# Conditioned layer-norm trunk with pooling, state-space branches and final layer norm

A Trainium2 kernel in Tile, and a series of changes to it. Each change is traced through the code, then its result is given.

The kernel builds a list `steps`, and `run` walks it: each weight step is loaded into a raw buffer, split into a rounded high part and a remainder, and multiplied in three products per k-tile into `acc` tiles of PSUM. Generators queued with `bg`, `fast` and `quick` do the convolution, pooling, state-space and normalisation work between steps, sharing the banks `pT`, `pR` and `pY` through `lock`, while `flush` holds the step list until a condition is true. Results live in the 54 slots of `arena`, and some are parked in the DRAM tile `spill`. In the tail, each `turn` transposes four output tiles into one PSUM bank, `rank` adds the layer-norm offset there by accumulation, and `put` scales the bank and stores it. Semaphores between engines and the reuse of tile slots come from the framework's dependency tracking over instructions in program order.

## The inputs

The reference program's inputs, by name, type and shape:

~~~text
x_prompt: float32 [1, 256, 4096]
x_sample: float32 [1, 32, 4096]
state_pool: float32 [1, 1, 15, 2048]
state_conv: float32 [1, 1, 3, 8192]
state_ssm: float32 [1, 1, 96, 64, 128]
c_prompt: float32 [1, 4096]
c_sample: float32 [1, 4096]
w_ada: float32 [1, 4096, 12288]
b_ada: float32 [1, 12288]
w_in: float32 [1, 4096, 18528]
w_pool: float32 [1, 4, 512, 512]
pool_scale: float32 [1, 2048]
conv_w: float32 [1, 4, 8192]
conv_b: float32 [1, 8192]
dt_bias: float32 [1, 96]
a_log: float32 [1, 96]
d_skip: float32 [1, 96]
ssd_norm_w: float32 [1, 6144]
w_out: float32 [1, 8192, 4096]
ln_g: float32 [1, 4096]
ln_b: float32 [1, 4096]
~~~

## The kernel

This version passes the check below. Parts that the changes do not touch are left out, as marked.

~~~python
import math
from collections import deque
from contextlib import ExitStack
import concourse.bass as bass
import concourse.tile as tile
from concourse import mybir
from concourse._compat import with_exitstack
F32 = mybir.dt.float32
F32R = mybir.dt.float32r
AF = mybir.ActivationFunctionType
ALU = mybir.AluOpType
PSUM = bass.MemoryType.PSUM
DRAM = bass.MemoryType.DRAM
P = 128
D = 4096
KT = D // P
NP = 256
NS = 32
N = NP + NS
WINS = (2, 4, 8, 16)
HIST = 15
ALPHA = 2.0 ** 0.25
LN_EPS = 1e-5
RMS_EPS = 1e-5
COL_U = 0
COL_G = 2048
COL_Z = 4096
COL_X = 10240
COL_B = 16384
COL_C = 17408
COL_DT = 18432
NSLOT = 54
RS = 4
RA = 5
HB = 3
LB = 2
SLABS = [2, 2] + [4] * 7
WINDOW = 5
MAXST = 6
LIM = 2.2
C_ID = 0
C_CAUS = 128
C_SEL = 256
C_RATIO = 258
# ... lines 45 to 51 left out
C_REP = 640
# ... lines 53 to 75 left out
    def __init__(self, eng, cost, pace=None):
        self.eng, self.cost, self.pace, self.t = eng, cost, pace, 0.0
    def __getattr__(self, name):
        f = getattr(self.eng, name)
        def call(out, *a, **k):
            now = self.pace.t if self.pace else 0.0
            self.t = max(self.t, now) + self.cost(name, out, a, k)
            return f(out, *a, **k)
        return call
def _n(ap):
    n = 1
    for d in ap.shape[1:]:
        n *= d
    return n
def cost_v(name, out, a, k):
    if name == "dma_start":
        return 0.0
    n = _n(out)
    if name == "bn_stats":
        n = 512
    rate = {"reciprocal": 8.3, "tensor_copy": 0.6, "tensor_scalar": 0.7}.get(name, 1.04)
    return 0.12 + rate * n / 1000
def cost_s(name, out, a, k):
    if name == "dma_start":
        return 0.06
    c = 0.1 + 0.83 * _n(out) / 1000
    for x in ("scale", "bias"):
        if x in k and not isinstance(k[x], (int, float)):
            c += 0.093
    return c
def cost_t(name, out, a, k):
    n = _n(out)
    if name == "transpose":
        return max(n, 64) / 2400
    if a[0].dtype == F32R:
        return n / 2400
    return (4 * n / 2400) / (128 // max(32, out.shape[0]))
class Step:
    def __init__(self):
        self.kind = "w"
        self.nel = 1024
        self.pe = None
        self.pre = None
        self.after = None
        self.raw = None
        self.rawid = None
        self.custom = None
        self.hi = None
        self.lo = None
@with_exitstack
def trunk(ctx, tc, A):
    nc = tc.nc
    T = Paced(nc.tensor, cost_t)
    V = Paced(nc.vector, cost_v, T)
    S = Paced(nc.scalar, cost_s, T)
    G = nc.gpsimd
    cp = ctx.enter_context(tc.tile_pool(name="cp", bufs=1))
    dr = ctx.enter_context(tc.tile_pool(name="dr", bufs=1, space=DRAM))
    ps = ctx.enter_context(tc.tile_pool(name="ps", bufs=1, space=PSUM))
    ctx.enter_context(tc.manual_schedule())
    hH = cp.tile([P, KT, N], F32R, name="hH")
    hL = cp.tile([P, KT, N], F32R, name="hL")
    arena = cp.tile([P, NSLOT, N], F32, name="arena")
    ring = ctx.enter_context(tc.tile_pool(name="ring", bufs=1))
    rawS = ring.tile([P, RS, 1024], F32, name="rawS")
    cst = cp.tile([P, C1], F32, name="cst")
    prm = cp.tile([P, P], F32, name="prm")
    badaT = cp.tile([P, 96], F32, name="badaT")
    convT = cp.tile([P, 8, 64], F32, name="convT")
    spT = cp.tile([P, HIST, 16], F32, name="spT")
    cT = cp.tile([P, KT, 2], F32, name="cT")
    mod = cp.tile([P, 96, 2], F32, name="mod")
    stats = cp.tile([P, 3, 2], F32, name="stats")
    sc96 = cp.tile([96, 4], F32, name="sc96")
    spill = dr.tile([64, P, N], F32, name="spill")
    ada = ps.tile([P, 512], F32, name="ada")
# ... lines 152 to 154 left out
    def pbank(tag):
        return ps.tile([P, 512], F32, tag=tag, name=tag)
    free = deque(range(NSLOT))
    class Slot:
        def __init__(self, i):
            self.i = i
            self.ap = arena[:, i, :]
        def rel(self):
            free.append(self.i)
    pending = deque()
# ... lines 165 to 169 left out
        def __init__(self, g):
            self.g = g
            self.at = 0
        def go(self):
            if self.at > clock[0]:
                return False
            try:
                r = next(self.g)
            except StopIteration:
                return None
            if r == "w":
                return False
            self.at = clock[0] + (r or 1)
            return True
    def bg(g):
        pending.append(Gen(g))
    def fast(g):
        quick.append(Gen(g))
# ... lines 188 to 201 left out
    def flush(cond):
        n = 0
        while not cond():
            T.t += 0.5
            tick()
            n += 1
            assert n < 20000, "background work does not end"
    reserve = [0]
    def alloc():
        flush(lambda: len(free) > reserve[0])
        return Slot(free.popleft())
    def galloc():
        while not free:
            yield "w"
        return Slot(free.popleft())
    busy = set()
    def lock(tag):
        while tag in busy:
            yield "w"
        busy.add(tag)
    def unlock(tag):
        busy.discard(tag)
    tokens = {"xf": 1, "cv": 2, "xt": 2, "m": 3, "xe": 1}
    def take(t):
        while tokens[t] == 0:
            yield "w"
        tokens[t] -= 1
    def give(t):
        tokens[t] += 1
    steps = []
    state = {"load": 0}
    def split_hi(st):
        st.hi = ring.tile([P, 1024], F32R, tag="hi", bufs=HB, name="hi")
        S.copy(st.hi[:, 0:st.nel], st.raw[:, 0:st.nel])
    def split_lo(st):
        st.lo = ring.tile([P, 1024], F32R, tag="lo", bufs=LB, name="lo")
        n = st.nel
        V.tensor_tensor(st.lo[:, 0:n], st.raw[:, 0:n], st.hi[:, 0:n].bitcast(F32), ALU.subtract)
        raw_free(st)
    rawA_ids = set()
    def raw_free(st):
        if st.rawid in rawA_ids and state.get("noA"):
            return
        rawfree.append((st.rawid, st.raw))
    rawfree = deque((i, rawS[:, i, :]) for i in range(RS))
    def loads():
        while state["load"] < len(steps) and rawfree:
            st = steps[state["load"]]
            st.rawid, st.raw = rawfree.popleft()
            st.custom(st.raw)
            state["load"] += 1
    def run():
        for t, st in enumerate(steps):
            if st.pre:
                st.pre()
            if st.kind != "a" or not steady[0]:
                tick()
            loads()
            ahead = 0
            i = t
            while i < min(state["load"], t + 5) and ahead < HB:
                if steps[i].kind == "w":
                    if steps[i].hi is None:
                        split_hi(steps[i])
                    if steps[i].lo is None and ahead < LB:
                        split_lo(steps[i])
                    ahead += 1
                i += 1
            loads()
            T.t = max(T.t, 1.46 * t)
            st.pe(st)
            if st.kind != "w":
                raw_free(st)
            if st.after:
                st.after()
    class Block:
        def __init__(self, nm, M, nk, evac, mv):
            self.nm, self.M, self.nk, self.evac, self.mv = nm, M, nk, evac, mv
            self.acc = None
            self.i = 0
        def pe(self, st, kts, cols):
            if self.acc is None:
                self.acc = [ps.tile([P, N], F32, tag="acc", bufs=4, name="acc") for _ in range(self.nm)]
            n = len(kts)
            hi = st.hi[:, 0:n * cols].rearrange("p (k c) -> p k c", k=n)
            lo = st.lo[:, 0:n * cols].rearrange("p (k c) -> p k c", k=n)
            last = self.i + n == self.nk
            M = self.M
            for m in range(self.nm):
                o = self.acc[m][0:M, :]
                cs = slice(m * M, m * M + M)
                for j, kt in enumerate(kts):
                    xh, xl = self.mv(kt)
                    T.matmul(o, hi[:, j, cs], xh, start=(self.i + j == 0), stop=False)
                    T.matmul(o, hi[:, j, cs], xl, start=False, stop=False)
                    T.matmul(o, lo[:, j, cs], xh, start=False, stop=(last and j == n - 1))
            if last:
                for m in range(self.nm):
                    self.evac(m, self.acc[m])
            self.i += n
    def hmv(kt):
        return hH[:, kt % KT, :], hL[:, kt % KT, :]
    def w_src(w, r0, nk, c0, nc_):
        return w[r0:r0 + nk * P, c0:c0 + nc_].rearrange("(k p) c -> p k c", p=P)
    def w_steps(blk, w, kts, colsegs, mvkts=None, before=None):
        out = []
        cols = sum(n for _, n in colsegs)
        per = 1024 // cols if cols > 96 else 4
        for a in range(0, len(kts), per):
            kk = kts[a:a + per]
            st = Step()
            st.nel = len(kk) * cols
            src = [(c0, n) for c0, n in colsegs]
            def custom(raw, kk=kk, src=src, n=st.nel):
                v = raw[:, 0:n].rearrange("p (k c) -> p k c", k=len(kk))
                o = 0
                for c0, w_ in src:
                    nc.sync.dma_start(v[:, :, o:o + w_], w_src(w, kk[0] * P, len(kk), c0, w_))
                    o += w_
            st.custom = custom
            mk = kk if mvkts is None else mvkts[a:a + per]
            st.pe = lambda s, mk=mk: blk.pe(s, mk, cols)
            out.append(st)
        if before:
            out[0].pre = before
        return out
# ... lines 328 to 330 left out
    def ada_steps(part, k0, nk, done_cb):
        out = []
        wid = nk * P
        per = 1024 // wid
        for a in range(0, KT, per):
            st = Step()
            st.kind = "a"
            def custom(raw, a=a):
                nc.sync.dma_start(raw.rearrange("p (k c) -> p k c", k=per),
                                  w_src(wada, a * P, per, part * D + k0 * P, wid))
            st.custom = custom
            def pe(s, a=a):
                v = s.raw.rearrange("p (k c) -> p k c", k=per)
                for q in range(per):
                    kt = a + q
                    r = 32 * (kt % 4)
                    T.matmul(ada[r:r + 2, 0:wid], cT[:, kt, :], v[:, q, :],
                             start=(kt < 4), stop=(kt >= KT - 4), skip_group_check=True)
            st.pe = pe
            out.append(st)
        def finish():
            yield from lock("ev")
            ev = evp.tile([P, 512], F32, tag="ev", bufs=1, name="ev")
            S.copy(ev[:, 0:wid], ada[:, 0:wid])
            yield 2
            yield from lock("pR")
            pm = pbank("pR")
            for q in range(nk):
                T.matmul(pm[:, 2 * q:2 * q + 2], ev[:, q * P:(q + 1) * P], sel,
# ... lines 360 to 364 left out
            if part == 1:
                V.scalar_tensor_tensor(dst, src, 1.0, bb, ALU.add, ALU.add)
            else:
                V.tensor_tensor(dst, src, bb, ALU.add)
            unlock("pR")
            unlock("ev")
            done_cb()
        def after():
            flush(lambda: "ev" not in busy)
            g = Gen(finish())
            g.go()
            quick.insert(0, g)
        out[-1].after = after
        return out
    S.dma_start(cst, A["consts"][:, 0:C1])
    V.memset(ada, 0.0)
    with tc.tile_pool(name="ini", bufs=1) as ini:
        c2 = ini.tile([64, P], F32, name="c2")
        S.dma_start(c2[0:32, :], A["c_prompt"].rearrange("o (k c) -> (o k) c", c=P))
        S.dma_start(c2[32:64, :], A["c_sample"].rearrange("o (k c) -> (o k) c", c=P))
        p4 = ini.tile([P, P], F32, name="p4")
        S.dma_start(p4[0:48, :], A["ssd_norm_w"].rearrange("o (k c) -> (o k) c", c=P))
        S.dma_start(p4[48:64, :], A["pool_scale"].rearrange("o (k c) -> (o k) c", c=P))
        S.dma_start(p4[64:96, :], A["ln_g"].rearrange("o (k c) -> (o k) c", c=P))
        S.dma_start(p4[96:128, :], A["ln_b"].rearrange("o (k c) -> (o k) c", c=P))
        ba = ini.tile([96, P], F32, name="ba")
        S.dma_start(ba, A["b_ada"].rearrange("o (k c) -> (o k) c", c=P))
        cw = ini.tile([P, 2, P], F32, name="cw")
        S.dma_start(cw, A["conv_w"].rearrange("o r (t c) -> (o r t) c", c=P).rearrange("(a p) c -> p a c", p=P))
        cb = ini.tile([64, P], F32, name="cb")
        S.dma_start(cb, A["conv_b"].rearrange("o (t c) -> (o t) c", c=P))
        sv = ini.tile([96, 2, P], F32, name="sv")
        S.dma_start(sv, A["state_conv"].rearrange("o b r (t c) -> (o b r t) c", c=P).rearrange("(a p) c -> p a c", p=96))
        sp = ini.tile([120, 2, P], F32, name="sp")
        S.dma_start(sp, A["state_pool"].rearrange("o b r (t c) -> (o b r t) c", c=P).rearrange("(a p) c -> p a c", p=120))
        S.dma_start(sc96[:, 0:1], A["dt_bias"].rearrange("o h -> h o"))
        S.dma_start(sc96[:, 1:2], A["a_log"].rearrange("o h -> h o"))
        S.dma_start(sc96[:, 2:3], A["d_skip"].rearrange("o h -> h o"))
        pt = pbank("pT")
        T.transpose(pt[:, 0:64], c2, ident[0:64, 0:64])
        th = ini.tile([P, 64], F32, name="th")
        S.activation(th, pt[:, 0:64], AF.Tanh, scale=0.5)
        V.scalar_tensor_tensor(th, th, 1.0, pt[:, 0:64], ALU.add, ALU.mult)
        V.tensor_scalar(cT.rearrange("p k s -> p s k"), th.rearrange("p (s k) -> p s k", s=2), 0.5, None, ALU.mult)
        pt = pbank("pR")
        T.transpose(pt[:, 0:P], p4, ident)
        T.transpose(pt[:, P:P + 96], ba, ident[0:96, 0:96])
        V.tensor_copy(prm, pt[:, 0:P])
        V.tensor_copy(badaT, pt[:, P:P + 96])
        V.tensor_scalar(prm[:, 48:64], prm[:, 48:64], 0.5, None, ALU.mult)
        pt = pbank("pY")
        T.transpose(pt[:, 0:128], cw[:, 0, :], ident)
        T.transpose(pt[:, 128:256], cw[:, 1, :], ident)
        T.transpose(pt[:, 256:320], cb, ident[0:64, 0:64])
        T.transpose(pt[:, 320:416], sv[:, 0, :], ident[0:96, 0:96])
        T.transpose(pt[:, 416:512], sv[:, 1, :], ident[0:96, 0:96])
        cvf = convT.rearrange("p r t -> p (r t)")
        V.tensor_scalar(cvf[:, 0:320], pt[:, 0:320], 0.5, None, ALU.mult)
        V.tensor_copy(cvf[:, 320:512], pt[:, 320:512])
        pt = pbank("pT")
        T.transpose(pt[:, 0:120], sp[:, 0, :], ident[0:120, 0:120])
        T.transpose(pt[:, 120:240], sp[:, 1, :], ident[0:120, 0:120])
        V.tensor_copy(spT.rearrange("p r t -> p (r t)"), pt[:, 0:240])
    xsrc = [(A["x_prompt"][0, 0:128, :], 128), (A["x_prompt"][0, 128:256, :], 128), (A["x_sample"][0], 32)]
    phA = ExitStack()
    evp = ctx.enter_context(tc.tile_pool(name="evp", bufs=1))
    pa = phA.enter_context(tc.tile_pool(name="pa", bufs=1))
    bst = pa.tile([P, 3, 8, 6], F32, name="bst")
    for i, (src, rows) in enumerate(xsrc):
        for c in range(4):
            st = Step()
            st.kind = "x"
            def custom(raw, src=src, rows=rows, c=c):
                nc.sync.dma_start(raw[0:rows, :], src[:, c * 1024:(c + 1) * 1024])
            st.custom = custom
            def pe(s, i=i, rows=rows, c=c):
                for q in range(2):
                    V.bn_stats(bst[0:rows, i, 2 * c + q, :], s.raw[0:rows, q * 512:(q + 1) * 512])
            st.pe = pe
            steps.append(st)
    def ln_stats():
        tmp = pa.tile([P, 3, 4], F32, name="lnt")
        for i, (src, rows) in enumerate(xsrc):
            r = slice(0, rows)
            V.bn_aggr(stats[r, i, :], bst[r, i, :, :])
            v, q, y, w = (tmp[r, i, k:k + 1] for k in range(4))
            rs = stats[r, i, 1:2]
            V.tensor_scalar(v, rs, LN_EPS, None, ALU.add)
            S.activation(q, v, AF.Sqrt)
            V.reciprocal(y, q)
            V.tensor_tensor(w, y, y, ALU.mult)
            V.tensor_tensor(w, w, v, ALU.mult)
            V.tensor_scalar(w, w, -0.5, 1.5, ALU.mult, ALU.add)
            V.tensor_tensor(rs, y, w, ALU.mult)
    steps[-1].after = ln_stats
    rawA_tile = pa.tile([P, RA, 1024], F32, name="rawA")
    for i in range(RA):
        rawfree.append((100 + i, rawA_tile[:, i, :]))
        rawA_ids.add(100 + i)
    def h_slab(k0, nk):
        xc = pa.tile([P, 3, 512], F32, tag="xc", bufs=1, name="xc")
        for i, (src, rows) in enumerate(xsrc):
            nc.sync.dma_start(xc[0:rows, i, 0:nk * P], src[:, k0 * P:(k0 + nk) * P])
        yield
        for i, (src, rows) in enumerate(xsrc):
            a = xc[0:rows, i, 0:nk * P]
            V.tensor_scalar(a, a, stats[0:rows, i, 0:1], stats[0:rows, i, 1:2], ALU.subtract, ALU.mult)
        yield
        while not mod_done[0] >= k0 + nk:
            yield "w"
        for tg in ("pT", "pY"):
            yield from lock(tg)
        for q in range(nk):
# ... lines 478 to 482 left out
            ht = pa.tile([P, N], F32, tag="ht", bufs=2, name="ht")
# ... lines 484 to 494 left out
    data = {}
    def blk_u(g):
        return [("u", 4 * g + m) for m in range(4)], [(COL_U + 512 * g, 512)]
    def blk_g(g):
        return [("g", 4 * g + m) for m in range(4)], [(COL_G + 512 * g, 512)]
    def blk_x(p, i):
        return [("x", 12 * p + 4 * i + m) for m in range(4)], [(COL_X + 1536 * p + 512 * i, 512)]
    def blk_z(p, i):
        return [("z", 12 * p + 4 * i + m) for m in range(4)], [(COL_Z + 1536 * p + 512 * i, 512)]
    def blk_bc(p):
        return ([("b", 2 * p), ("b", 2 * p + 1), ("c", 2 * p), ("c", 2 * p + 1)],
                [(COL_B + 256 * p, 256), (COL_C + 256 * p, 256)])
    blk_dt = ([("dt", 0)], [(COL_DT, 96)])
    setA = [blk_u(0), blk_g(0), blk_u(1), blk_g(1), blk_u(2), blk_g(2), blk_dt, blk_bc(0),
            blk_x(0, 0), blk_x(0, 1), blk_x(0, 2), blk_z(0, 0), blk_z(0, 1), blk_z(0, 2)]
    afterA = []
    def mk_evacA(keys, s, M):
        def evac(m, acc):
            k = keys[m]
            if s == 0:
                data[k] = alloc()
                S.copy(data[k].ap[0:M, :], acc[0:M, :])
            else:
                d = data[k].ap[0:M, :]
                V.tensor_tensor(d, acc[0:M, :], d, ALU.add)
            if s == len(SLABS) - 1 and m == len(keys) - 1:
                afterA[0](keys)
        return evac
    LEAD = 6
    wstream, astream, need = [], [], []
    k0 = 0
    for s, nk in enumerate(SLABS):
        cnt = []
        def part_done(cnt=cnt, e=k0 + nk):
            cnt.append(1)
            if len(cnt) == 2:
                mod_done[0] = e
        SL = ada_steps(0, k0, nk, part_done) + ada_steps(1, k0, nk, part_done)
        def pre(k0=k0, nk=nk):
            bg(h_slab(k0, nk))
        SL[0].pre = pre
        astream += SL
        need.append((len(wstream), len(astream)))
        for bi, (keys, segs) in enumerate(setA):
            M = 96 if keys[0][0] == "dt" else 128
# ... lines 540 to 542 left out
                def before(e=k0 + nk):
                    flush(lambda: h_done[0] >= e)
            wstream += w_steps(blk, win, list(range(k0, k0 + nk)), segs, before=before)
        if s == len(SLABS) - 1:
            nlast = len(wstream) - need[-1][0]
        k0 += nk
    a = need[0][1]
    steps.extend(astream[:a])
    for i, w_ in enumerate(wstream):
        steps.append(w_)
        want = a
        for w0, a1 in need:
            if w0 > i:
                left = w0 - LEAD - i
                want = max(want, a1 if left <= 0 else a + math.ceil((a1 - a) / (left + 1)))
        steps.extend(astream[a:want])
        a = want
    lastA = [wstream[-nlast]]
    def noA():
        state["noA"] = True
        keep = [r for r in rawfree if r[0] not in rawA_ids]
        rawfree.clear()
        rawfree.extend(keep)
    st = steps[steps.index(lastA[0]) - 10]
    st.after = (lambda prev=st.after: (prev() if prev else None, noA()))
    sdp = identr = acH = acL = dtt = dec = S0 = S1 = rep = ones = plp = pkH = pkL = ssp = fdp = None
    def open_steady():
        nonlocal sdp, identr, acH, acL, dtt, dec, S0, S1, rep, ones, plp, pkH, pkL
        steady[0] = True
        flush(lambda: not quick and not active and not pending)
        phA.close()
        sdp = sdx.enter_context(tc.tile_pool(name="sdp", bufs=1))
        identr = sdp.tile([96, 96], F32R, name="identr")
        acH = sdp.tile([96, 320], F32R, name="acH")
        acL = sdp.tile([96, 320], F32R, name="acL")
        dtt = sdp.tile([P, 3, 96], F32, name="dtt")
        dec = sdp.tile([P, 3, 96], F32, name="dec")
        S0 = sdp.tile([P, 96, 10], F32, name="S0")
        S1 = sdp.tile([P, 96, 2], F32, name="S1")
        rep = sdp.tile([P, 2, 48], F32, name="rep")
        ones = sdp.tile([P, P], F32, name="ones")
        V.memset(ones, 1.0)
        S.copy(identr, ident[0:96, 0:96])
        plp = poolx.enter_context(tc.tile_pool(name="plp", bufs=1))
        pkH = plp.tile([P, 4, N], F32R, name="pkH")
        pkL = plp.tile([P, 4, N], F32R, name="pkL")
# ... lines 589 to 591 left out
    def mark(key, gen):
        yield from gen
        done[key] = True
    def outrows(keys, nrow, outs):
        yield from lock("pT")
        tl = sdp.tile([P, 8 * HIST], F32, tag="tl", bufs=1, name="tl")[:, 0:8 * nrow].rearrange("p (m s x) -> p m s x", m=4, s=2)
# ... lines 598 to 606 left out
        sg = evp.tile([P, 512], F32, tag="ev", bufs=1, name="ev")[0:2 * nrow, :]
# ... lines 608 to 614 left out
    def post_z(k):
        sl = data[k]
        yield from take("cv")
        th = sdp.tile([P, 291], F32, tag="acc", bufs=2, name="zth")
        S.activation(th[:, 0:N], sl.ap, AF.Tanh, scale=0.5)
        yield
        V.scalar_tensor_tensor(sl.ap, th[:, 0:N], 1.0, sl.ap, ALU.add, ALU.mult)
        give("cv")
        yield
    def post_conv(k, ct):
        sl = data[k]
        yield from take("cv")
        b = sdp.tile([P, 294], F32, tag="cbuf", bufs=2, name="cbuf")
# ... lines 628 to 632 left out
        a = sdp.tile([P, 291], F32, tag="acc", bufs=2, name="cacc")
# ... lines 634 to 665 left out
    def pool_rows(g):
        keys = [("u", 4 * g + m) for m in range(4)]
        yield from outrows(keys, HIST, [(0, 512, npp[:, 512 * g:512 * g + 512], nps[:, 512 * g:512 * g + 512])])
        done[("rows", g)] = True
    def pool_tile(g, m):
# ... lines 671 to 675 left out
        bufs = [plp.tile([P, 318], F32, tag="pb%d" % i, bufs=1, name="pb%d" % i) for i in range(3 if g else 2)]
# ... lines 677 to 698 left out
    def pool_group(g, put):
        for m in range(4):
            put(pool_tile(g, m))
        put(pool_rows(g))
        return
        yield
    def pool_evac(g):
        def evac(m, acc):
            ku, kg = ("u", 4 * g + m), ("g", 4 * g + m)
            j = 4 * g + m
            su, sg_ = data[ku], data[kg]
            V.scalar_tensor_tensor(su.ap, acc, prm[:, 48 + j:49 + j], sg_.ap, ALU.mult, ALU.mult)
            G.dma_start(spill[j], su.ap)
            su.rel()
            sg_.rel()
            done[("wp", g)] = m == 3
        return evac
    def dt_gen():
# ... lines 717 to 748 left out
        att = tp.tile([P, 3, 96], F32, tag="att", name="att")
# ... lines 750 to 806 left out
        rv = tp.tile([96, 2, 48], F32, tag="rv", name="rv")
# ... lines 808 to 820 left out
    def ssd_prep(g):
# ... lines 822 to 825 left out
        Gt = ssp.tile([P, 448], F32, tag="G", bufs=1, name="G")
        Bt = ssp.tile([P, 3, P], F32, tag="Bt", bufs=1, name="Bt")
# ... lines 828 to 853 left out
    def decay_pe(h):
        yield from lock("pR")
        pr = pbank("pR")
        w = identr[:, h:h + 1].to_broadcast([96, P])
        T.matmul(pr[:, 0:320], w, acH, start=True, stop=False)
        T.matmul(pr[:, 0:320], w, acL, start=False, stop=True)
        return pr
    def decay_exp(h, pr):
        yield from take("m")
        m = ssp.tile([P, 448], F32, tag="m", bufs=3, name="m")
# ... lines 864 to 873 left out
    def ssd_tile(j):
# ... lines 875 to 890 left out
        xd = ssp.tile([P, 3, P], F32, tag="xd", bufs=2, name="xd")
# ... lines 892 to 902 left out
        xe = ssp.tile([P, 3, P], F32, tag="xe", bufs=1, name="xe")
# ... lines 904 to 1004 left out
    def mk_evac(keys):
        def evac(m, acc):
            k = keys[m]
            data[k] = alloc()
            S.copy(data[k].ap, acc)
            if m == len(keys) - 1:
                if keys[0][0] == "u":
                    fast(pool_group(keys[0][1] // 4, fast))
                else:
                    fast(post_block(keys, fast))
        return evac
    def add_block(bl):
        keys, segs = bl
        blk = Block(len(keys), 128, KT, mk_evac(keys), hmv)
        return w_steps(blk, win, list(range(KT)), segs)
    def pkmv(kt):
        return pkH[:, kt, :], pkL[:, kt, :]
    def add_wp(g):
        blk = Block(4, 128, 4, pool_evac(g), pkmv)
        def before():
            flush(lambda: done.get(("pk", g)) == 4 and done.get(("rows", g)) and all(done.get(("g", 4 * g + m)) for m in range(4)))
        return w_steps(blk, A["w_pool"][0, g], [0, 1, 2, 3], [(0, 512)], before=before)
    gate = []
    for j in range(8):
        def gate_done():
            done["gate"] = done.get("gate", 0) + 1
        gate += ada_steps(2, 4 * j, 4, gate_done)
    def with_gate(ws, every):
        out = []
        for i, w_ in enumerate(ws):
            out.append(w_)
            if gate and i % every == every - 1:
                out.append(gate.pop(0))
        return out
    def start_post(keys):
        k = keys[0]
        if k[0] == "u":
            fast(pool_group(k[1] // 4, fast))
        elif k[0] == "g":
            fast(post_block(keys, fast))
        elif k[0] == "dt":
            bg(dt_gen())
        else:
            bg(post_block(keys, bg))
    afterA.append(start_post)
    lastA[0].pre = (lambda prev=lastA[0].pre: (prev(), open_steady()))
    last_ws = wstream[-nlast:]
    def insert_after(w_, new):
        i = steps.index(w_) + 1
        steps[i:i] = new
    insert_after(last_ws[12 + 1 + 2 + 1], add_wp(0))
    insert_after(last_ws[12 + 1 + 2 + 7], add_wp(1))
    ws = (add_block(blk_bc(1)) + add_wp(2) + add_block(blk_u(3)) + add_block(blk_g(3))
          + add_block(blk_x(1, 0)) + add_wp(3))
    steps.extend(with_gate(ws, 3))
    ssx = ExitStack()
    def open_ssd():
        nonlocal ssp
        flush(lambda: done.get(("wp", 3)) and done.get("dt"))
        poolx.close()
        ssp = ssx.enter_context(tc.tile_pool(name="ssp", bufs=1))
        reserve[0] = 4
        for p in range(4):
            queue_pair(p)
    def open_last():
        nonlocal fdp, ones
        flush(lambda: done.get(("s", 7)))
        ssx.close()
        sdx.close()
        fdp = ctx.enter_context(tc.tile_pool(name="fdp", bufs=1))
        ones = fdp.tile([P, P], F32, name="ones")
        V.memset(ones, 1.0)
        fs["gb"] = fdp.tile([6, D], F32R, name="gb")
        fs["lhs"] = fdp.tile([6, N], F32R, name="lhs")
        for nm in ("s", "c", "q"):
            fs[nm] = alloc().ap
        for j in range(2):
            xfb[j] = x_block(j)
        bg(gb_rows())
        for d in range(16):
            bg(prepare(d))
    def queue_pair(p):
        for g in (2 * p, 2 * p + 1):
            bg(ssd_prep(g))
            for q in range(6):
                bg(ssd_tile(6 * g + q))
            bg(ssd_fin(g))
    mload = {}
    def mix_load(kt):
        sl = alloc()
        flush(lambda: kt < 16 or done.get(("s", (kt - 16) // 6)))
        nc.sync.dma_start(sl.ap, spill[kt])
        mload[kt] = sl
    def mix_split(kt):
        sl = mload.pop(kt)
        q = kt % KT
        S.copy(hH[:, q, :], sl.ap)
        V.tensor_tensor(hL[:, q, :], sl.ap, hH[:, q, :].bitcast(F32), ALU.subtract)
        sl.rel()
    def reload_hooks(ws, base):
        LA = 3
        for i, st in enumerate(ws):
            def after(prev=st.after, i=i):
                if prev:
                    prev()
                for q in (range(2 * LA) if i == 0 else range(2 * i + 2 * LA - 2, min(KT, 2 * i + 2 * LA))):
                    mix_load(base + q)
                mix_split(base + 2 * i)
                mix_split(base + 2 * i + 1)
            st.after = after
    for p in range(1, 4):
        bl = ([blk_bc(p), blk_x(p, 0)] if p > 1 else []) + [blk_x(p, i) for i in (1, 2)] + [blk_z(p, i) for i in range(3)]
        ws = []
        for b in bl:
            ws += add_block(b)
        if p == 1:
            ws[0].pre = open_ssd
        if p == 3:
            reload_hooks(ws[-16:], 0)
        steps.extend(with_gate(ws, 3))
    o = {}
    def evac_o(hf, j):
        def evac(m, acc):
            d = 4 * j + m
            if hf == 0:
                o[d] = alloc()
                S.copy(o[d].ap, acc)
                return
            flush(lambda: done.get(("p", d)))
            sl = o[d].ap
            for c, q in ((slice(0, NP), 0), (slice(NP, N), 1)):
                V.scalar_tensor_tensor(sl[:, c], acc[:, c], mod[:, 64 + d, q:q + 1], sl[:, c], ALU.mult, ALU.add)
            if d < KT - 1:
                bg(gather(d))
        return evac
    def x_block(j):
        xc = fdp.tile([P, 3, 512], F32, tag="xf", bufs=2, name="xf")
        for i, (src, rows) in enumerate(xsrc):
            nc.sync.dma_start(xc[0:rows, i, :], src[:, j * 512:(j + 1) * 512])
        return xc
    fs = {}
    xfb = {}
    def gb_rows():
        t = yield from galloc()
        raw = t.ap[0:64, 0:P]
        nc.sync.dma_start(raw[0:32, :], A["ln_g"].rearrange("o (k c) -> (o k) c", c=P))
        nc.sync.dma_start(raw[32:64, :], A["ln_b"].rearrange("o (k c) -> (o k) c", c=P))
        u = yield from galloc()
        hl = u.ap[0:64, 0:2 * P].bitcast(F32R).rearrange("p (a c) -> p a c", a=2)
        yield 4
        S.copy(hl[:, 0, :], raw)
        V.tensor_tensor(hl[:, 1, :], raw, hl[:, 0, :].bitcast(F32), ALU.subtract)
        t.rel()
        yield
        for r in range(6):
            p = 32 * (r // 3)
            G.dma_start(fs["gb"][r:r + 1, :].rearrange("o (k c) -> o k c", c=P), hl[p:p + 32, (r % 3) % 2, :])
        u.rel()
        yield
    def prepare(d):
        j, m = divmod(d, 4)
        while done.get("gate", 0) < 8 or j not in xfb or (d >= 16 and not done.get("center")):
            yield "w"
        if d < 4:
            yield 5
        sl = o[d]
        S.activation(sl.ap[:, 0:NP], sl.ap[:, 0:NP], AF.Copy, scale=mod[:, 64 + d, 0:1])
        S.activation(sl.ap[:, NP:N], sl.ap[:, NP:N], AF.Copy, scale=mod[:, 64 + d, 1:2])
        tg = ("pT", "pR")[d % 2]
        yield from lock(tg)
        xc = xfb[j]
        pt = pbank(tg)
        T.transpose(pt[:, 0:128], xc[:, 0, m * P:(m + 1) * P], ident)
        T.transpose(pt[:, 128:256], xc[:, 1, m * P:(m + 1) * P], ident)
        T.transpose(pt[:, 256:288], xc[0:32, 2, m * P:(m + 1) * P], ident[0:32, 0:32])
        yield
        V.scalar_tensor_tensor(sl.ap, pt[:, 0:N], ALPHA, sl.ap, ALU.mult, ALU.add)
        unlock(tg)
        if d >= 16:
            V.tensor_tensor(sl.ap, sl.ap, fs["c"], ALU.subtract)
        done[("p", d)] = True
        done[("x4", j)] = done.get(("x4", j), 0) + 1
        if done[("x4", j)] == 4:
            del xfb[j]
            if j + 2 < 8:
                xfb[j + 2] = x_block(j + 2)
        yield
    def gather(d):
        sl = o[d]
        if d >= 16:
            while not done.get("center"):
                yield "w"
            yield from sums(d)
            return
        if d == 0:
            V.tensor_copy(fs["s"], sl.ap)
        else:
            while not done.get(("r", d - 1)):
                yield "w"
# ... lines 1204 to 1221 left out
    def center(d):
        V.tensor_tensor(o[d].ap, o[d].ap, fs["c"], ALU.subtract)
        yield from sums(d)
    def sums(d):
        sl = o[d]
        V.tensor_tensor(fs["s"], fs["s"], sl.ap, ALU.add)
        t = yield from galloc()
        S.activation(t.ap, sl.ap, AF.Square)
        yield
        V.tensor_tensor(fs["q"], fs["q"], t.ap, ALU.add)
        S.activation(sl.ap, sl.ap, AF.Copy, scale=prm[:, 64 + d:65 + d])
        t.rel()
        yield
    TOK = 96
    def add_sums(s_, q_):
        for n, (k, src) in enumerate(((0, s_[0]), (1, q_[0]), (0, s_[1]), (1, q_[1]))):
            for i in range(3):
                T.matmul(ada[0:TOK, 3 * k + i:3 * k + i + 1], src[:, i * TOK:(i + 1) * TOK], ones[:, 0:1],
                         start=n == 0 and i == 0, stop=n >= 2, skip_group_check=True)
    for hf in range(2):
        for j in range(8):
            kts = list(range(hf * KT, hf * KT + KT))
            ws = []
            if hf == 1 and j == 7:
                for m in range(4):
                    blk = Block(1, 128, KT, (lambda m_, acc, m=m: evac_o(1, 7)(m, acc)), hmv)
                    ws += w_steps(blk, wout, kts, [(512 * j + P * m, P)])
            else:
                blk = Block(4, 128, KT, evac_o(hf, j), hmv)
                ws = w_steps(blk, wout, kts, [(512 * j, 512)])
            if hf == 0 and j == 7:
                reload_hooks(ws, KT)
            if hf == 1 and j == 0:
                ws[0].pre = open_last
            steps.extend(with_gate(ws, 3))
    run()
    flush(lambda: not quick and not pending and not active)
    tmp = fdp.tile([TOK, 36], F32, name="tmp")
    hi = fdp.tile([TOK, 3, 2], F32R, name="hi")
    row = fdp.tile([TOK, 3, 6], F32, name="row")
    ms, v, sq, y, w, st = (tmp[:, c:c + n] for c, n in ((0, 6), (6, 3), (9, 3), (12, 3), (15, 3), (18, 6)))
    ns = st.rearrange("p (i k) -> p i k", k=2)
    nmu, sd = ns[:, :, 0], ns[:, :, 1]
    stage = [rawS[:, k // 2, 512 * (k % 2):512 * (k % 2) + 512] for k in range(2 * RS)]
    for _ in range(2):
        xc = fdp.tile([P, 3, 512], F32, tag="xf", bufs=2, name="xf")
        stage += [xc[:, i, :] for i in range(3)]
    yp, ys = A["y_prompt"][0], A["y_sample"][0]
    groups = [(i, j) for j in range(8) for i in range(3)]
    banks = ["acc", "acc", "acc", "acc", "pT", "pR"]
    gp = {}
    def turn(n):
        i, j = groups[n]
        tg = banks[n % 6]
        pt = gp[n] = ps.tile([P, 512], F32, tag=tg, bufs=4 if tg == "acc" else 1, name=tg)
        for m in range(4):
            T.matmul(pt[0:TOK, m * P:(m + 1) * P], o[4 * j + m].ap[:, i * TOK:(i + 1) * TOK], ident,
                     start=m == 0, stop=False, is_transpose=True, skip_group_check=True)
    last = o[KT - 1].ap
    lastq = alloc().ap
    S.activation(lastq, last, AF.Square)
    add_sums((fs["s"], last), (fs["q"], lastq))
    for n in range(6):
        turn(n)
    V.tensor_scalar(ms, ada[0:TOK, 0:6], 1.0 / D, None, ALU.mult)
    V.tensor_tensor(v, ms[:, 0:3], ms[:, 0:3], ALU.mult)
    V.scalar_tensor_tensor(v, ms[:, 3:6], LN_EPS, v, ALU.add, ALU.subtract)
    S.activation(sq, v, AF.Sqrt)
    V.tensor_scalar(nmu, ms[:, 0:3], -1.0, None, ALU.mult)
# ... lines 1291 to 1301 left out
    S.activation(last, last, AF.Copy, scale=prm[:, 64 + KT - 1:64 + KT])
    def rank(n):
        i, j = groups[n]
        T.matmul(gp[n][0:TOK, :], fs["lhs"][:, i * TOK:(i + 1) * TOK], fs["gb"][:, 512 * j:512 * j + 512],
                 start=False, stop=True, skip_group_check=True)
    def put(n):
        i, j = groups[n]
        pt = gp.pop(n)
        c = slice(512 * j, 512 * j + 512)
        sg = stage[n % len(stage)][0:TOK, :]
        if n % 2:
            S.activation(sg, pt[0:TOK, :], AF.Copy, scale=y[:, i:i + 1])
        else:
            V.tensor_scalar(sg, pt[0:TOK, :], y[:, i:i + 1], None, ALU.mult)
        if i < 2:
            nc.sync.dma_start(yp[i * TOK:(i + 1) * TOK, c], sg)
        else:
            nc.sync.dma_start(yp[192:256, c], sg[0:64, :])
            G.dma_start(ys[:, c], sg[64:96, :])
    pt = pbank("pY")
    for i in range(3):
        T.transpose(pt[0:6, i * TOK:(i + 1) * TOK], row[:, i, :], ident[0:TOK, 0:TOK])
    V.tensor_copy(fs["lhs"], pt[0:6, 0:N])
    for n in range(6):
        rank(n)
    for n in range(24):
        put(n)
        if n + 6 < 24:
            turn(n + 6)
            rank(n + 6)
_INS = ["x_prompt", "x_sample", "state_pool", "state_conv", "state_ssm", "c_prompt", "c_sample",
        "w_ada", "b_ada", "w_in", "w_pool", "pool_scale", "conv_w", "conv_b", "dt_bias", "a_log",
        "d_skip", "ssd_norm_w", "w_out", "ln_g", "ln_b"]
_OUTS = [("y_prompt", (1, 256, 4096)), ("y_sample", (1, 32, 4096)),
         ("new_pool_prompt", (1, 1, 15, 2048)), ("new_conv_prompt", (1, 1, 3, 8192)),
         ("new_ssm_prompt", (1, 1, 96, 64, 128)),
         ("new_pool_sample", (1, 1, 15, 2048)), ("new_conv_sample", (1, 1, 3, 8192)),
         ("new_ssm_sample", (1, 1, 96, 64, 128))]
def kernel(**inputs):
    import numpy as np
    import concourse.bacc as bacc
    from concourse.bass_utils import run_bass_kernel_spmd
    nc = bacc.Bacc("TRN2", target_bir_lowering=False, num_devices=1)
# ... lines 1345 to 1347 left out
    for n, a in feed.items():
        arrays[n] = a
        A[n] = nc.dram_tensor(n, a.shape, mybir.dt.from_np(a.dtype), kind="ExternalInput").ap()
    for n, shape in _OUTS:
        A[n] = nc.dram_tensor(n, shape, F32, kind="ExternalOutput").ap()
# ... lines 1353 to 1357 left out
~~~

## The check

Each version is built for the chip and then run in the instruction-level simulator with its race detector on. The run must end, and the outputs must be finite and agree with the reference within bounds. A version can fail by a data race (a PSUM bank conflict among them), a semaphore race, a deadlock, NaN or inf, wrong values, a read of memory that it has not written, or a refusal by the build. The simulator fills memory that was never written with NaN and refuses most reads of bytes that still belong to an earlier tile. Tile gives a tile its slot at its first write; tiles of one tag take their slots in the order in which the code first writes them, while other ready work may be reordered; a deadlock over slots is found when the kernel is built.

## Change 1, to the kernel above

~~~diff
--- before.py
+++ after.py
@@ -1268,12 +1268,15 @@
         stage += [xc[:, i, :] for i in range(3)]
     yp, ys = A["y_prompt"][0], A["y_sample"][0]
     groups = [(i, j) for j in range(8) for i in range(3)]
-    banks = ["acc", "acc", "acc", "acc", "pT", "pR"]
+    banks = ["acc", "acc", "acc", "acc", "pT", "pR", "ada"]
     gp = {}
     def turn(n):
         i, j = groups[n]
-        tg = banks[n % 6]
-        pt = gp[n] = ps.tile([P, 512], F32, tag=tg, bufs=4 if tg == "acc" else 1, name=tg)
+        tg = banks[n % 7]
+        if tg == "ada":
+            pt = gp[n] = ada
+        else:
+            pt = gp[n] = ps.tile([P, 512], F32, tag=tg, bufs=4 if tg == "acc" else 1, name=tg)
         for m in range(4):
             T.matmul(pt[0:TOK, m * P:(m + 1) * P], o[4 * j + m].ap[:, i * TOK:(i + 1) * TOK], ident,
                      start=m == 0, stop=False, is_transpose=True, skip_group_check=True)
~~~

The change adds the `ada` bank as a seventh entry of `banks`, so that `turn` cycles over seven banks while the closing loop still runs six groups ahead. Two things are to be checked: whether `ms` has taken the sums out of `ada` before `turn` writes a group there, and whether every bank's earlier group has gone through `put` before `turn` hands that bank out again.

`add_sums` leaves six columns of sums in `ada`, and `V.tensor_scalar(ms, ada[0:TOK, 0:6], 1.0 / D, None, ALU.mult)` reads them. The loop before that read calls `turn` for n = 0 to 5, which picks four `acc` slots, `pT` and `pR`. The entry "ada" first comes up at n = 6, in the closing loop after `put(0)`. That write follows the `ms` read on the same tile in program order, so the PE is made to wait for VectorE.

The m = 0 transpose there has `start` set. By the Trainium skill's page "PSUM — Partial Sum Buffer" this clears the bank's written-bits in the three quadrants of 96 partitions, so the old bits of columns 0 to 5 are gone. The other three transposes set the remaining columns, and `rank` adds onto all 512.

With seven entries, group n + 6 takes the place of group n − 1. `turn(n + 6)` follows `put(n)`, so `put(n - 1)` was issued a trip earlier. Groups 6, 13 and 20 share `ada`; group 7 takes the `acc` slot of group 0. Each bank has been read before it is rewritten.

Verdict: it passes the check.

Result: the version passed the check.

## Change 2, on top of change 1

~~~diff
--- before.py
+++ after.py
@@ -35,6 +35,10 @@
 HB = 3
 LB = 2
 SLABS = [2, 2] + [4] * 7
+LEAD = 4
+WPAT = [21, 41, 73, 105]
+GEV0 = 4
+GEV = 3
 WINDOW = 5
 MAXST = 6
 LIM = 2.2
@@ -336,11 +340,11 @@
             st = Step()
             st.kind = "a"
             def custom(raw, a=a):
-                nc.sync.dma_start(raw.rearrange("p (k c) -> p k c", k=per),
+                nc.sync.dma_start(raw[:, 0:per * wid].rearrange("p (k c) -> p k c", k=per),
                                   w_src(wada, a * P, per, part * D + k0 * P, wid))
             st.custom = custom
             def pe(s, a=a):
-                v = s.raw.rearrange("p (k c) -> p k c", k=per)
+                v = s.raw[:, 0:per * wid].rearrange("p (k c) -> p k c", k=per)
                 for q in range(per):
                     kt = a + q
                     r = 32 * (kt % 4)
@@ -505,7 +509,7 @@
         return ([("b", 2 * p), ("b", 2 * p + 1), ("c", 2 * p), ("c", 2 * p + 1)],
                 [(COL_B + 256 * p, 256), (COL_C + 256 * p, 256)])
     blk_dt = ([("dt", 0)], [(COL_DT, 96)])
-    setA = [blk_u(0), blk_g(0), blk_u(1), blk_g(1), blk_u(2), blk_g(2), blk_dt, blk_bc(0),
+    setA = [blk_u(0), blk_g(0), blk_u(1), blk_g(1), blk_u(2), blk_dt, blk_bc(0),
             blk_x(0, 0), blk_x(0, 1), blk_x(0, 2), blk_z(0, 0), blk_z(0, 1), blk_z(0, 2)]
     afterA = []
     def mk_evacA(keys, s, M):
@@ -520,7 +524,6 @@
             if s == len(SLABS) - 1 and m == len(keys) - 1:
                 afterA[0](keys)
         return evac
-    LEAD = 6
     wstream, astream, need = [], [], []
     k0 = 0
     for s, nk in enumerate(SLABS):
@@ -551,10 +554,9 @@
     for i, w_ in enumerate(wstream):
         steps.append(w_)
         want = a
-        for w0, a1 in need:
-            if w0 > i:
-                left = w0 - LEAD - i
-                want = max(want, a1 if left <= 0 else a + math.ceil((a1 - a) / (left + 1)))
+        for w0, a1 in [x for x in need if x[0] > i][:2]:
+            left = w0 - LEAD - i
+            want = max(want, a1 if left <= 0 else a + math.ceil((a1 - a) / (left + 1)))
         steps.extend(astream[a:want])
         a = want
     lastA = [wstream[-nlast]]
@@ -1049,14 +1051,12 @@
     afterA.append(start_post)
     lastA[0].pre = (lambda prev=lastA[0].pre: (prev(), open_steady()))
     last_ws = wstream[-nlast:]
-    def insert_after(w_, new):
-        i = steps.index(w_) + 1
-        steps[i:i] = new
-    insert_after(last_ws[12 + 1 + 2 + 1], add_wp(0))
-    insert_after(last_ws[12 + 1 + 2 + 7], add_wp(1))
-    ws = (add_block(blk_bc(1)) + add_wp(2) + add_block(blk_u(3)) + add_block(blk_g(3))
-          + add_block(blk_x(1, 0)) + add_wp(3))
-    steps.extend(with_gate(ws, 3))
+    ws = add_block(blk_bc(1)) + add_block(blk_g(2)) + add_block(blk_u(3)) + add_block(blk_g(3)) + add_block(blk_x(1, 0))
+    mids = last_ws + ws
+    steps.extend(with_gate(ws, GEV0))
+    for g, at in enumerate(WPAT):
+        i = steps.index(mids[at - 1]) + 1
+        steps[i:i] = add_wp(g)
     ssx = ExitStack()
     def open_ssd():
         nonlocal ssp
@@ -1074,8 +1074,8 @@
         fdp = ctx.enter_context(tc.tile_pool(name="fdp", bufs=1))
         ones = fdp.tile([P, P], F32, name="ones")
         V.memset(ones, 1.0)
-        fs["gb"] = fdp.tile([6, D], F32R, name="gb")
-        fs["lhs"] = fdp.tile([6, N], F32R, name="lhs")
+        fs["gb"] = fdp.tile([P, D], F32R, name="gb")
+        fs["lhs"] = fdp.tile([P, N], F32R, name="lhs")
         for nm in ("s", "c", "q"):
             fs[nm] = alloc().ap
         for j in range(2):
@@ -1121,7 +1121,7 @@
             ws[0].pre = open_ssd
         if p == 3:
             reload_hooks(ws[-16:], 0)
-        steps.extend(with_gate(ws, 3))
+        steps.extend(with_gate(ws, GEV0))
     o = {}
     def evac_o(hf, j):
         def evac(m, acc):
@@ -1150,6 +1150,13 @@
         nc.sync.dma_start(raw[0:32, :], A["ln_g"].rearrange("o (k c) -> (o k) c", c=P))
         nc.sync.dma_start(raw[32:64, :], A["ln_b"].rearrange("o (k c) -> (o k) c", c=P))
         u = yield from galloc()
+        z = yield from galloc()
+        V.memset(z.ap, 0.0)
+        S.copy(fs["lhs"], z.ap)
+        for c in range(0, D, 512):
+            S.copy(fs["gb"][:, c:c + 512].rearrange("p (a n) -> p a n", a=2), z.ap[:, 0:256].unsqueeze(1).to_broadcast([P, 2, 256]))
+            yield
+        z.rel()
         hl = u.ap[0:64, 0:2 * P].bitcast(F32R).rearrange("p (a c) -> p a c", a=2)
         yield 4
         S.copy(hl[:, 0, :], raw)
@@ -1233,11 +1240,11 @@
         t.rel()
         yield
     TOK = 96
-    def add_sums(s_, q_):
-        for n, (k, src) in enumerate(((0, s_[0]), (1, q_[0]), (0, s_[1]), (1, q_[1]))):
+    def add_sums(s_, q_, first):
+        for k, src in enumerate((s_, q_)):
             for i in range(3):
                 T.matmul(ada[0:TOK, 3 * k + i:3 * k + i + 1], src[:, i * TOK:(i + 1) * TOK], ones[:, 0:1],
-                         start=n == 0 and i == 0, stop=n >= 2, skip_group_check=True)
+                         start=first and k + i == 0, stop=not first, skip_group_check=True)
     for hf in range(2):
         for j in range(8):
             kts = list(range(hf * KT, hf * KT + KT))
@@ -1253,7 +1260,7 @@
                 reload_hooks(ws, KT)
             if hf == 1 and j == 0:
                 ws[0].pre = open_last
-            steps.extend(with_gate(ws, 3))
+            steps.extend(with_gate(ws, GEV))
     run()
     flush(lambda: not quick and not pending and not active)
     tmp = fdp.tile([TOK, 36], F32, name="tmp")
@@ -1283,8 +1290,10 @@
     last = o[KT - 1].ap
     lastq = alloc().ap
     S.activation(lastq, last, AF.Square)
-    add_sums((fs["s"], last), (fs["q"], lastq))
-    for n in range(6):
+    add_sums(fs["s"], fs["q"], True)
+    turn(0)
+    add_sums(last, lastq, False)
+    for n in range(1, 6):
         turn(n)
     V.tensor_scalar(ms, ada[0:TOK, 0:6], 1.0 / D, None, ALU.mult)
     V.tensor_tensor(v, ms[:, 0:3], ms[:, 0:3], ALU.mult)
@@ -1324,14 +1333,15 @@
     pt = pbank("pY")
     for i in range(3):
         T.transpose(pt[0:6, i * TOK:(i + 1) * TOK], row[:, i, :], ident[0:TOK, 0:TOK])
-    V.tensor_copy(fs["lhs"], pt[0:6, 0:N])
-    for n in range(6):
+    V.tensor_copy(fs["lhs"][0:6, :], pt[0:6, 0:N])
+    turn(6)
+    for n in range(7):
         rank(n)
     for n in range(24):
         put(n)
-        if n + 6 < 24:
-            turn(n + 6)
-            rank(n + 6)
+        if n + 7 < 24:
+            turn(n + 7)
+            rank(n + 7)
 _INS = ["x_prompt", "x_sample", "state_pool", "state_conv", "state_ssm", "c_prompt", "c_sample",
         "w_ada", "b_ada", "w_in", "w_pool", "pool_scale", "conv_w", "conv_b", "dt_bias", "a_log",
         "d_skip", "ssd_norm_w", "w_out", "ln_g", "ln_b"]
~~~

The change re-spaces the weight, gate and `add_wp` steps, moves `blk_g(2)` later, widens `gb` and `lhs` to 128 zeroed partitions, and keeps seven output groups in flight. Two things are to be checked: whether each `before` in `add_wp` waits only on work issued ahead of its `WPAT` position, and whether partitions 6 to 127 of `gb` and `lhs` are zero when `rank` contracts them.

In the last slab a 512-column block has two steps and `blk_dt` one, so the thirteen blocks of `setA` give 25 steps. Groups 0 and 1 end their u and g blocks at 2, 4, 6 and 8, `blk_u(2)` ends at 10 and `blk_z(0, 0)` at 21. The blocks of `ws` have 16 steps each, ending at 41, 57 (`blk_g(2)`), 73 (`blk_u(3)`), 89 (`blk_g(3)`) and 105. `WPAT` puts the groups after 21, 41, 73 and 105, while the later block of each pair ended at 4, 8, 57 and 89. All four positions are block ends, where `evac` has emptied the four `acc` tiles, so `Block(4, ...)` finds its slots.

`gb_rows` copies zeros over the whole of `lhs` and, in eight pieces of 512, over all 4096 columns of `gb`. Later writes touch only rows 0 to 5: six `G.dma_start` calls and `V.tensor_copy(fs["lhs"][0:6, :], pt[0:6, 0:N])`. Dependency tracking keeps these overlapping writes in order, so rows 6 to 127 contribute zero.

`turn(n + 7)` takes the bank that `put(n)` has just read, and `turn(6)` follows the `ms` read of `ada`.

Verdict: it passes the check.

Result: the version passed the check.

## Change 3, on top of change 2

~~~diff
--- before.py
+++ after.py
@@ -382,34 +382,38 @@
         return out
     S.dma_start(cst, A["consts"][:, 0:C1])
     V.memset(ada, 0.0)
-    with tc.tile_pool(name="ini", bufs=1) as ini:
-        c2 = ini.tile([64, P], F32, name="c2")
-        S.dma_start(c2[0:32, :], A["c_prompt"].rearrange("o (k c) -> (o k) c", c=P))
-        S.dma_start(c2[32:64, :], A["c_sample"].rearrange("o (k c) -> (o k) c", c=P))
-        p4 = ini.tile([P, P], F32, name="p4")
-        S.dma_start(p4[0:48, :], A["ssd_norm_w"].rearrange("o (k c) -> (o k) c", c=P))
-        S.dma_start(p4[48:64, :], A["pool_scale"].rearrange("o (k c) -> (o k) c", c=P))
-        S.dma_start(p4[64:96, :], A["ln_g"].rearrange("o (k c) -> (o k) c", c=P))
-        S.dma_start(p4[96:128, :], A["ln_b"].rearrange("o (k c) -> (o k) c", c=P))
-        ba = ini.tile([96, P], F32, name="ba")
-        S.dma_start(ba, A["b_ada"].rearrange("o (k c) -> (o k) c", c=P))
-        cw = ini.tile([P, 2, P], F32, name="cw")
-        S.dma_start(cw, A["conv_w"].rearrange("o r (t c) -> (o r t) c", c=P).rearrange("(a p) c -> p a c", p=P))
-        cb = ini.tile([64, P], F32, name="cb")
-        S.dma_start(cb, A["conv_b"].rearrange("o (t c) -> (o t) c", c=P))
-        sv = ini.tile([96, 2, P], F32, name="sv")
-        S.dma_start(sv, A["state_conv"].rearrange("o b r (t c) -> (o b r t) c", c=P).rearrange("(a p) c -> p a c", p=96))
-        sp = ini.tile([120, 2, P], F32, name="sp")
-        S.dma_start(sp, A["state_pool"].rearrange("o b r (t c) -> (o b r t) c", c=P).rearrange("(a p) c -> p a c", p=120))
-        S.dma_start(sc96[:, 0:1], A["dt_bias"].rearrange("o h -> h o"))
-        S.dma_start(sc96[:, 1:2], A["a_log"].rearrange("o h -> h o"))
-        S.dma_start(sc96[:, 2:3], A["d_skip"].rearrange("o h -> h o"))
-        pt = pbank("pT")
-        T.transpose(pt[:, 0:64], c2, ident[0:64, 0:64])
-        th = ini.tile([P, 64], F32, name="th")
-        S.activation(th, pt[:, 0:64], AF.Tanh, scale=0.5)
-        V.scalar_tensor_tensor(th, th, 1.0, pt[:, 0:64], ALU.add, ALU.mult)
-        V.tensor_scalar(cT.rearrange("p k s -> p s k"), th.rearrange("p (s k) -> p s k", s=2), 0.5, None, ALU.mult)
+    inis = []
+    def ini(rows, n):
+        inis.append(Slot(free.popleft()))
+        return inis[-1].ap[0:rows, 0:n]
+    c2 = ini(64, P)
+    S.dma_start(c2[0:32, :], A["c_prompt"].rearrange("o (k c) -> (o k) c", c=P))
+    S.dma_start(c2[32:64, :], A["c_sample"].rearrange("o (k c) -> (o k) c", c=P))
+    p4 = ini(P, P)
+    S.dma_start(p4[0:48, :], A["ssd_norm_w"].rearrange("o (k c) -> (o k) c", c=P))
+    S.dma_start(p4[48:64, :], A["pool_scale"].rearrange("o (k c) -> (o k) c", c=P))
+    S.dma_start(p4[64:96, :], A["ln_g"].rearrange("o (k c) -> (o k) c", c=P))
+    S.dma_start(p4[96:128, :], A["ln_b"].rearrange("o (k c) -> (o k) c", c=P))
+    ba = ini(96, P)
+    S.dma_start(ba, A["b_ada"].rearrange("o (k c) -> (o k) c", c=P))
+    cw = ini(P, 2 * P).rearrange("p (a c) -> p a c", a=2)
+    S.dma_start(cw, A["conv_w"].rearrange("o r (t c) -> (o r t) c", c=P).rearrange("(a p) c -> p a c", p=P))
+    cb = ini(64, P)
+    S.dma_start(cb, A["conv_b"].rearrange("o (t c) -> (o t) c", c=P))
+    sv = ini(96, 2 * P).rearrange("p (a c) -> p a c", a=2)
+    S.dma_start(sv, A["state_conv"].rearrange("o b r (t c) -> (o b r t) c", c=P).rearrange("(a p) c -> p a c", p=96))
+    sp = ini(120, 2 * P).rearrange("p (a c) -> p a c", a=2)
+    S.dma_start(sp, A["state_pool"].rearrange("o b r (t c) -> (o b r t) c", c=P).rearrange("(a p) c -> p a c", p=120))
+    S.dma_start(sc96[:, 0:1], A["dt_bias"].rearrange("o h -> h o"))
+    S.dma_start(sc96[:, 1:2], A["a_log"].rearrange("o h -> h o"))
+    S.dma_start(sc96[:, 2:3], A["d_skip"].rearrange("o h -> h o"))
+    pt = pbank("pT")
+    T.transpose(pt[:, 0:64], c2, ident[0:64, 0:64])
+    th = ini(P, 64)
+    S.activation(th, pt[:, 0:64], AF.Tanh, scale=0.5)
+    V.scalar_tensor_tensor(th, th, 1.0, pt[:, 0:64], ALU.add, ALU.mult)
+    V.tensor_scalar(cT.rearrange("p k s -> p s k"), th.rearrange("p (s k) -> p s k", s=2), 0.5, None, ALU.mult)
+    def params():
         pt = pbank("pR")
         T.transpose(pt[:, 0:P], p4, ident)
         T.transpose(pt[:, P:P + 96], ba, ident[0:96, 0:96])
@@ -429,6 +433,8 @@
         T.transpose(pt[:, 0:120], sp[:, 0, :], ident[0:120, 0:120])
         T.transpose(pt[:, 120:240], sp[:, 1, :], ident[0:120, 0:120])
         V.tensor_copy(spT.rearrange("p r t -> p (r t)"), pt[:, 0:240])
+        for sl in inis:
+            sl.rel()
     xsrc = [(A["x_prompt"][0, 0:128, :], 128), (A["x_prompt"][0, 128:256, :], 128), (A["x_sample"][0], 32)]
     phA = ExitStack()
     evp = ctx.enter_context(tc.tile_pool(name="evp", bufs=1))
@@ -460,7 +466,10 @@
             V.tensor_tensor(w, w, v, ALU.mult)
             V.tensor_scalar(w, w, -0.5, 1.5, ALU.mult, ALU.add)
             V.tensor_tensor(rs, y, w, ALU.mult)
-    steps[-1].after = ln_stats
+    def x_done():
+        ln_stats()
+        params()
+    steps[-1].after = x_done
     rawA_tile = pa.tile([P, RA, 1024], F32, name="rawA")
     for i in range(RA):
         rawfree.append((100 + i, rawA_tile[:, i, :]))
~~~

The change stages the start-up parameters in `arena` slots instead of the `ini` pool, and defers most of their transposes to `params`, called after the last x step. Two things are to be checked: whether `prm`, `badaT`, `convT` and `spT` are written before their first readers, and whether nothing else holds `pR`, `pY` or `pT` when `params` uses them without `lock`.

The twelve x steps stand first in `steps`, and `x_done` is the `after` of the twelfth. Its `params` writes `prm`, `badaT`, `convT` and `spT`. The code that uses parameters runs after these steps, for example `finish` from an ada step's `after`, convolution and pooling from `start_post`, `pool_evac` from an `add_wp` step. `cT`, which the ada matmuls read, is still computed before `run()`. The eight staging slots are popped from `free` before any `alloc` and released after their last read is issued; later writers of those `arena` bytes are ordered behind the reads.

`lock` is called only inside generators, and generators enter through `bg`, `fast` or `quick.insert`. The printed calls sit in `SL[0].pre`, in block evacuations, in ada `after` hooks and in the later `open_` and queue functions, all attached to steps past the twelfth. An x step's `pe` issues only `V.bn_stats`. So `busy` is empty when `params` runs. Its `pT` tile waits for the readers of the first `pT` tile, both already issued, and each bank is copied out by VectorE inside `params`.

Verdict: it passes the check.

Result: the version passed the check.

## Change 4, to the kernel above

~~~diff
--- before.py
+++ after.py
@@ -1275,8 +1275,9 @@
         tg = banks[n % 6]
         pt = gp[n] = ps.tile([P, 512], F32, tag=tg, bufs=4 if tg == "acc" else 1, name=tg)
         for m in range(4):
-            T.matmul(pt[0:TOK, m * P:(m + 1) * P], o[4 * j + m].ap[:, i * TOK:(i + 1) * TOK], ident,
-                     start=m == 0, stop=False, is_transpose=True, skip_group_check=True)
+            T.transpose(pt[0:TOK, m * P:(m + 1) * P], o[4 * j + m].ap[:, i * TOK:(i + 1) * TOK], ident)
+    for n in range(6):
+        turn(n)
     last = o[KT - 1].ap
     lastq = alloc().ap
     S.activation(lastq, last, AF.Square)
~~~

The change makes `turn` use `T.transpose` in place of the flagged `T.matmul`, and adds a loop of six `turn` calls ahead of the existing one. Two things are to be checked: whether the `acc`, `pT` and `pR` slots of the first six calls are released for the second six, and whether the written-bits of all 512 columns are set when `rank` accumulates.

The first six `turn` calls take four `acc` slots, `pT` and `pR`, and each tile's only accessors are its four transposes. The second six calls replace the entries of `gp`, so `put` never reads the earlier tiles. Those transposes wait on nothing later, so the slots come free once they complete and the second six proceed.

`T.transpose` is given no `start`, so each call is a single-matmul group of its own and carries `first_mm`. The Trainium skill's page "PSUM — Partial Sum Buffer" states that `first_mm` clears the written-bits of the whole 2 KiB bank in the quadrants written, leaving the data. The call for m = 0 sets columns 0 to 127, m = 1 clears them and sets 128 to 255, and m = 3 ends with bits set only on 384 to 511.

`rank` then writes all 512 columns with `start=False`. Columns 384 to 511 accumulate. Columns 0 to 383 have clear bits, so the transposed values there are overwritten by the offset term alone. This holds for all 24 groups that `put` stores through `yp` and `ys`, so three quarters of the columns of both y outputs lose their main term.

Verdict: it gives wrong values.

Result: the version gave wrong values.

~~~text
output 0 (1, 256, 4096): relative error 8.695e-01 (under 2e-2 is asked for); farthest at (0, 12, 94): 0.1776415854692459 for 23.272977828979492
output 1 (1, 32, 4096): relative error 8.635e-01 (under 2e-2 is asked for); farthest at (0, 13, 1797): -0.11741824448108673 for 22.5792236328125
output 2 (1, 1, 15, 2048): relative error 6.568e-07 (under 2e-2 is asked for); farthest at (0, 0, 0, 1897): -1.6969032287597656 for -1.6969066858291626
output 3 (1, 1, 3, 8192): relative error 6.595e-07 (under 2e-2 is asked for); farthest at (0, 0, 0, 4148): 2.262866735458374 for 2.2628698348999023
output 4 (1, 1, 96, 64, 128): relative error 3.677e-06 (under 2e-2 is asked for); farthest at (0, 0, 7, 54, 74): 3.514566421508789 for 3.514582395553589
[cut]
~~~

## Change 5, to the kernel above

~~~diff
--- before.py
+++ after.py
@@ -306,7 +306,7 @@
     def w_steps(blk, w, kts, colsegs, mvkts=None, before=None):
         out = []
         cols = sum(n for _, n in colsegs)
-        per = 1024 // cols if cols > 96 else 4
+        per = 2 if cols > 128 else 4
         for a in range(0, len(kts), per):
             kk = kts[a:a + per]
             st = Step()
~~~

The change sets `per` in `w_steps` to two k-tiles for blocks wider than 128 columns and to four otherwise, in place of a quotient of 1024. Two things are to be checked: whether `Block.pe` still starts and stops each accumulation exactly once over its `nk` k-tiles, and whether `custom` fills every element of `raw` that `split_hi` and `split_lo` read for `st.nel`.

The printed `w_steps` calls have `cols` of 512, 96 or 128. At 512 both expressions give 2, and at 96 both give 4. Only the four blocks of `hf == 1 and j == 7`, each with one `(512 * j + P * m, P)` segment, move from 8 k-tiles per step to 4. The 32 k-tiles of each become eight steps. In `Block.pe`, `self.i` runs 0, 4, ..., 28. `start` is true only for `self.i + j == 0`, and `last` only at 28 + 4 = 32 = `nk`, with `stop` on j = 3 of the final product. The one `acc` tile is therefore started, stopped and evacuated once per block.

`st.nel` for these steps is 4 × 128 = 512. `custom` views `raw[:, 0:512]` as four k-tiles of 128 columns, and its single segment fills all of them. `split_hi` and `split_lo` read `0:st.nel`, the same 512 elements, and `pe` reads `0:n * cols`, again 512, so these steps touch no element past the first 512.

Neither `reload_hooks` call counts these steps: one takes `ws[-16:]` of 512-column blocks, the other the block at `hf == 0 and j == 7`.

Verdict: it passes the check.

Result: the version passed the check.
